# A change to a kernel

A Trainium2 kernel in raw Bass. Each change is traced through the code before it is run; then its result is given, and at the end why.

## The inputs

From the reference program:

~~~python
D_MODEL = 1024
BATCH = 1
SEQ = 512
DEPTH = 1
FOX_HEADS = 4
FOX_HEAD_DIM = D_MODEL // 16
RET_HEADS = 4
RET_HEAD_DIM = D_MODEL // 16
GDN_HEADS = 4
GDN_HEAD_DIM = D_MODEL // 8
FOX_WIDTH = FOX_HEADS * FOX_HEAD_DIM
RET_WIDTH = RET_HEADS * RET_HEAD_DIM
GDN_WIDTH = GDN_HEADS * GDN_HEAD_DIM
D_MIX = FOX_WIDTH + RET_WIDTH + GDN_WIDTH
Q_BLOCK = 128
RET_CHUNK = 128
GDN_CHUNK = 64
CONV_WIDTH = 4
RET_ANGLE_BASE = 10000.0
N_GROUPS = 4
EXPERTS_PER_GROUP = 8
TOP_K_EXPERTS = 2
EXPERT_FF = D_MODEL // 4
NORM_EPS = 1e-6
IN_SPLITS = (FOX_WIDTH, FOX_WIDTH, FOX_WIDTH, FOX_HEADS,
             RET_WIDTH, RET_WIDTH, RET_WIDTH, RET_WIDTH,
             GDN_WIDTH, GDN_WIDTH, GDN_WIDTH, GDN_WIDTH, GDN_HEADS, GDN_HEADS)
D_IN = sum(IN_SPLITS)
kernel_name = "hybrid_fox_retnet_gdn_hmoe"
F32 = jnp.float32
~~~

The reference program's inputs, by name, type and shape:

~~~text
x: float32 [1, 512, 1024]
norm1_w: float32 [1, 1024]
w_in: float32 [1, 1024, 3852]
fox_forget_bias: float32 [1, 4]
gdn_conv_w: float32 [1, 4, 1536]
gdn_a_log: float32 [1, 4]
gdn_dt_bias: float32 [1, 4]
gdn_norm_w: float32 [1, 128]
w_out: float32 [1, 1024, 1024]
norm2_w: float32 [1, 1024]
router_group_w: float32 [1, 1024, 4]
router_group_b: float32 [1, 4]
router_expert_w: float32 [1, 1024, 32]
router_expert_b: float32 [1, 4, 8]
expert_w1: float32 [1, 4, 8, 1024, 256]
expert_w3: float32 [1, 4, 8, 1024, 256]
expert_w2: float32 [1, 4, 8, 256, 1024]
final_norm_w: float32 [1024]
~~~

## The kernel

This version passes the check below. Parts that the changes do not touch are left out, as marked.

~~~python
from contextlib import ExitStack
import math
import numpy as np
import concourse.bass as bass
from concourse import mybir
F32 = mybir.dt.float32
F32R = mybir.dt.float32r
BF16 = mybir.dt.bfloat16
I32 = mybir.dt.int32
U32 = mybir.dt.uint32
ACT = mybir.ActivationFunctionType
ALU = mybir.AluOpType
AX_X = mybir.AxisListType.X
P = 128
# ... lines 15 to 19 left out
NH = 4
# ... lines 21 to 30 left out
LEVELS = 6
HB = P // 2
# ... lines 33 to 41 left out
GIDX = {g[1]: i for i, g in enumerate(GROUPS)}
# ... lines 43 to 53 left out
for _g, (_n, _i, _parts, _, _, _, _kind) in enumerate(GRANULES):
# ... lines 55 to 68 left out
for _i in range(LEVELS):
    AFTER[18 + _i].append(("lv", 0, _i))
# ... lines 71 to 73 left out
for _i in range(LEVELS - 1):
    AFTER[25 + _i].append(("lv", 1, _i))
AFTER[26].append(("silu",))
AFTER[29] += [("lv", 1, LEVELS - 1), ("fin", 1)]
FOX = [(u // T, u % T) for u in range(NH // 2 * T)]
# ... lines 79 to 82 left out
RS = {0: (0, 0), 1: (0, 2), 3: (2, 0), 4: (2, 2)}
RO = {2: (0, 1), 5: (2,), 6: (3,)}
MT = [4, 5, 6, 7, 2, 3]
PW = [S - j * P for j in range(T)]
POFF = [sum(PW[:j]) for j in range(T)]
def tensor_orders():
    a, b = [("par",)], [("xT", t, i) for t in range(T) for i in range(2)]
    for g in range(GR_IN):
        if g % 2 == 0:
            kind = GROUPS[g // 2][0]
            a += [("y", g // 2, n) for n in range(T if kind == "n" else 2)]
        for task in AFTER[g]:
            if task[0] == "vt":
                b.append(task)
            elif task[0] == "gcum":
                b.append(task)
            elif task[0] in ("ss", "ssT"):
                b.append(task)
            elif task[0] == "kt":
                b.append(task)
            elif task[0] == "prep":
                b += [(n, task[1]) for n in ("bB", "KK", "QK")]
            elif task[0] == "xt":
# ... lines 106 to 114 stand in the diff
                    b += [("wT", t), ("u0", t)]
    b += [("rT", i) for i in range(4)]
    for k in range(KSTEPS):
        if k < NFOX:
            a += [("fS", k, i) for i in range(2)]
        if 1 <= k <= NFOX:
            a += [("fT", k - 1, i) for i in range(2)]
        if k >= 2:
            a.append(("fO", k - 2))
        if k in WS:
            b.append(("wS", WS[k]))
        if k in OO:
            b.append(("o", OO[k]))
            if OO[k] < T - 1:
                b.append(("Sp", OO[k]))
        if k in RS:
            n, j0 = RS[k]
            b += [("rS", n + i, j) for j in (j0, j0 + 1) for i in range(2)]
        for n in RO.get(k, ()):
            b.append(("rO", n))
    b += [("mT", c) for c in MT]
    for n in range(NOUT):
        a += [("y", NIN + n, t) for t in range(T)]
# ... lines 138 to 154 left out
for _name, _n in [("ident", P), ("eps", 1), ("eps128", 1), ("ones", P), ("iota", CAP), ("tok1", T), ("thr", 8),
                  ("desc", NE), ("gdesc", NG), ("rankm", P), ("tri", P), ("strict", P), ("negmask", P), ("nM1", HB), ("id64", HB),
                  ("cos", T * 32), ("sin", T * 32), ("nM", (LEVELS - 1) * HB), ("dm", NH * S)]:
# ... lines 158 to 161 left out
def constant_table():
# ... lines 163 to 167 left out
    row, col = r[:, None], r[None, :]
    put("tri", row <= col)
    put("rankm", row < col)
    put("ident", row == col)
# ... lines 172 to 175 left out
    blk = row // HB * HB + np.arange(HB)[None, :]
    put("nM1", -((row % 2 == 0) & (blk == row + 1)).astype(np.float32))
    put("id64", row == blk)
    lv = []
    for n in range(LEVELS - 1):
        b = 2 << n
        lv.append(-((row // (2 * b) == blk // (2 * b)) & (row % (2 * b) >= b) & (blk % (2 * b) < b)).astype(np.float32))
    put("nM", np.stack(lv, 1))
# ... lines 184 to 202 left out
def build(nc, consts, x, n1w, w_in, foxb, convw, alog, dtb, gnw, w_out, n2w, rgw, rgb, rew, reb,
# ... lines 204 to 216 left out
    with ExitStack() as ctx:
        def at(name, shape, offset, dt=F32):
            return nc.alloc_sbuf_tensor_at(name, shape, dt, offset=BASE + offset)
        def sem(name):
            return ctx.enter_context(nc.semaphore(name))
        arena = ctx.enter_context(nc.sbuf_tensor("arena", [P, (229344 - BASE) // 4 - 16], F32))
        CT = at("CT", [P, NCONST], C0)
        def const(name, *dims):
            a, n = CONST[name]
            v = CT[:, a:a + n]
            return v if not dims else v.rearrange(dims[0], **dims[1])
        tri, ident, strict = const("tri"), const("ident"), const("strict")
        maskb = const("negmask").bitcast(BF16)
        ones, eps = const("ones"), const("eps")
        nM = const("nM", "p (l n) -> p l n", dict(l=LEVELS - 1))
        id64 = const("id64")
        dm = const("dm", "p (h n) -> p h n", dict(h=NH))
        cosT = const("cos", "p (t n) -> p t n", dict(t=T))
        sinT = const("sin", "p (t n) -> p t n", dict(t=T))
# ... lines 236 to 281 left out
        Nm, Xm, Um, Ym, Dm = (pair(n, i) for i, n in enumerate(("Nm", "Xm", "Um", "Ym", "Dm")))
        two = lambda a: a.rearrange("p (a b) n -> p a b n", a=2)
        gb01 = at("gb01", [P, 2, 2, 2, P], R9 + 12 * KB)
        gB = [gb01[:, 0], gb01[:, 1]] + [mix[:, 2 * i:2 * i + 2, 0:256].rearrange("p a (b n) -> p a b n", b=2) for i in range(2)]
        def compact(a, n):
            return a.rearrange("p h n -> p (h n)")[:, n * NH * HB:(n + 1) * NH * HB].rearrange("p (h n) -> p h n", h=NH)
        Xc, Uc, Yc = [compact(a, 0) for a in Xm], [compact(a, 1) for a in Xm], [compact(a, 0) for a in Ym]
        UP, DN = slice(0, HB), slice(HB, P)
# ... lines 290 to 311 left out
        az, e8, dd, sv, qv, hv = (sml(80 + 32 * i, 32).rearrange("p (t n) -> p t n", t=T) for i in range(6))
        eb, beta, gg, ea = sml(272, 16), sml(288, 16), sml(304, 16), sml(320, 4)
        cum = sml(336, 48)
        _, egc, tl, etl, bgc, sp8 = sml(384, 16), sml(400, 16), sml(416, 16), sml(432, 16), sml(448, 16), sml(464, 32)
        sp8 = sp8.rearrange("p (t n) -> p t n", t=T)
        lf, lfc = sml(496, 16), sml(608, 16)
        rowsG, rowsF = small[0:16, 640:768], small[0:16, 768:896]
        ssk, ssq, rks, br, bgr, etr = (sml(512 + 16 * i, 16) for i in range(6))
        pb = [ctx.enter_context(nc.psum_tensor(f"bank{i}", [P, 512], F32)) for i in range(8)]
        full = [sem(f"full{i}") for i in range(8)]
        free = [sem(f"free{i}") for i in range(8)]
        s_const = sem("s_const"); s_const2 = sem("s_const2"); s_n1 = sem("s_n1"); s_cw = sem("s_cw"); s_par = sem("s_par")
        s_x = [sem(f"s_x{t}") for t in range(T)]
        raw_full = [sem(f"raw_full{i}") for i in range(3)]
        whi_done = sem("whi_done"); wlo_done = sem("wlo_done"); half_used = sem("half_used")
        ssx_done = sem("ssx_done"); xn_done = sem("xn_done"); hhi_done = sem("hhi_done")
        act_self = sem("act_self"); dve_self = sem("dve_self"); pool_self = sem("pool_self")
        tap0_done = sem("tap0_done"); silu_done = sem("silu_done")
        z_in = sem("z_in"); gexp_in = sem("gexp_in"); gexp_done = sem("gexp_done"); gates_done = sem("gates_done")
        cum_done = sem("cum_done"); rows_done = sem("rows_done"); cexp_done = sem("cexp_done")
        vb_done = sem("vb_done"); s_bw = sem("s_bw"); s_cB = sem("s_cB"); s_gB = [sem(f"s_gB{t}") for t in range(T)]; xe_done = sem("xe_done")
        sq_done = sem("sq_done"); root_done = sem("root_done"); ss_read = sem("ss_read"); kt_done = sem("kt_done")
        d_raw = sem("d_raw"); d_exp = sem("d_exp"); ds_ready = sem("ds_ready")
        di_ready = sem("di_ready"); qg_ready = sem("qg_ready")
        uinit = sem("uinit")
        y_copied = sem("y_copied")
        rot_done = sem("rot_done")
        sx_ready = sem("sx_ready"); pe_ready = sem("pe_ready"); pf_ready = sem("pf_ready"); foxh_done = sem("foxh_done")
        zg_done = sem("zg_done"); sqr_done = sem("sqr_done"); ssr_done = sem("ssr_done"); rtr_done = sem("rtr_done")
        mixr_done = sem("mixr_done"); mixg_done = sem("mixg_done"); rk_done = sem("rk_done"); silu2_done = sem("silu2_done"); s_x2 = sem("s_x2in")
        s_out = sem("s_out")
        def psum(name):
            return pb[BANK[name][0]]
        def part(a, g):
            n, w = len(GRANULES[g][3]), GRANULES[g][5]
            if n == HK:
                return a[:, :, 0:w]
            return a.rearrange("p c n -> p (c n)")[:, 0:n * w].rearrange("p (c n) -> p c n", c=n)
        def out_chunks(n):
            c0, w = OUTB[n]
            return range(c0 // P, (c0 + w) // P)
        def vb4(name, r=slice(0, P)):
            return psum(name)[r, 0:NH * HB].rearrange("p (h n) -> p h n", h=NH)
        def wait_full(e, name):
            b, n = BANK[name]
            e.wait_ge(full[b], n + 1)
        def wait_read(e, name):
            b, n = BANK[name]
            e.wait_ge(free[b], n + 1)
        def release(ins, name):
            return ins.then_inc(free[BANK[name][0]], 1)
        tcol = {"v0": 8, "v1": 10, "k0": 4, "k1": 6, "q0": 0, "q1": 2}
        CONVN = {"v0": 0, "v1": 2, "k0": 4, "k1": 6, "q0": 8, "q1": 10}
# ... lines 365 to 423 left out
        s_rw = sem("s_rw"); ss2_done = sem("ss2_done"); s_h2d = sem("s_h2d")
        rf_done = sem("rf_done"); one_set = sem("one_set"); pass_done = sem("pass_done"); rw_ready = sem("rw_ready"); lg_used = sem("lg_used"); ssp_done = sem("ssp_done"); ssp_sum = sem("ssp_sum"); r2_done = sem("r2_done")
        rexp_in = sem("rexp_in"); rexp_done = sem("rexp_done")
        m_done = sem("m_done"); route_done = sem("route_done")
        slots_freed = sem("slots_freed")
        w1_full = [sem(f"w1_full{i}") for i in range(4)]
        w3_full = [sem(f"w3_full{i}") for i in range(3)]
        w2_full = [sem(f"w2_full{i}") for i in range(3)]
        sel_ready = sem("sel_ready"); idx_full = sem("idx_full"); idx_ready = sem("idx_ready"); gathered = [sem(f"gathered{i}") for i in range(3)]
        xt_full = sem("xt_full"); xt_ready = sem("xt_ready"); up_full = sem("up_full"); gate_full = sem("gate_full"); sa_ready = sem("sa_ready"); loop_self = sem("loop_self"); next_rank = sem("next_rank"); pool_step = sem("pool_step")
        hid_ready = sem("hid_ready"); ht_full = sem("ht_full"); ht_ready = sem("ht_ready")
        oyA = sem("oyA"); oyB = sem("oyB"); scattered = [sem(f"scattered{i}") for i in range(3)]; s_fn = sem("s_fn")
        s_y = [sem(f"s_y{t}") for t in range(T)]
        s_zero = sem("s_zero"); zero_set = sem("zero_set"); gw_ready = sem("gw_ready"); tok_ready = sem("tok_ready"); rows_half = sem("rows_half"); w1_half = sem("w1_half")
        selt_full = sem("selt_full"); last_full = sem("last_full"); yy_done = sem("yy_done")
        LAST = [(0, 1), (2, 3), (4, 7), (5, 6)]
        acc_done = sem("acc_done")
        ssf_done = sem("ssf_done"); fin_done = sem("fin_done")
# ... lines 442 to 460 left out
        def _(sp):
# ... lines 462 to 465 left out
            sp.dma_start(n1b[:, :], n1w[0:1, :].broadcast_to([P, D])).then_inc(s_n1, 16)
# ... lines 467 to 481 left out
            for dst, src in ((PDT[:, :], dtb[0:1, :].broadcast_to([P, 4])),
                             (PAL[:, :], alog[0:1, :].broadcast_to([P, 4])),
                             (PFB[:, :], foxb[0:1, :].broadcast_to([P, 4])),
                             (PRB[:, 0:NG], rgb[0:1, :].broadcast_to([P, NG])),
                             (PRB[:, NG:], reb.rearrange("a g e -> a (g e)").broadcast_to([P, NE])),
                             (PGN[:, :], gnw[0:1, :].broadcast_to([P, P]))):
# ... lines 488 to 492 left out
            def keys_in():
                for h in range(NH):
                    sp.dma_start(cB8[:, h, :].rearrange("p (t n) -> p t n", t=T),
                                 cbd.ap()[0:1].rearrange("o (t h) p -> o h t p", h=NH)[:, h].broadcast_to([P, T, P])
                                 ).then_inc(s_cB, 16)
            def rows_in(t):
                sp.dma_start(gB[t], cbd.ap()[1:2, NH * t:NH * (t + 1), :].rearrange("o (a b) n -> o a b n", a=2).broadcast_to([P, 2, 2, P])
# ... lines 500 to 583 left out
            sp.dma_start(fnb[:, :], fnw.rearrange("(a d) -> a d", a=1).broadcast_to([P, D])).then_inc(s_fn, 16)
# ... lines 585 to 593 left out
        def _(pe):
            order = {0: list(ORDER_A), 1: list(ORDER_B)}
            def begin(name):
                b, n = BANK[name]
                assert order[b // 4].pop(0) == name, name
                if n:
                    pe.wait_ge(free[b], n)
                return pb[b]
            def end(ins, name):
                ins.then_inc(full[BANK[name][0]], 1)
            def granule(g, ready=None, between=None):
# ... lines 605 to 607 left out
                for b in range(T if kind == "n" else 2):
# ... lines 609 to 611 left out
                    ps = begin(name) if at == 0 else psum(name)
# ... lines 613 to 615 left out
                    for c, kc in enumerate(chunks):
# ... lines 617 to 623 left out
                            o = ps[:, :]
                            terms = ((hi[:, c, ch], hHi[:, kc, :]), (hi[:, c, ch], hLo[:, kc, :]),
                                     (lo[:, c, ch], hHi[:, kc, :]))
                        for i, (l, r) in enumerate(terms):
                            m = pe.matmul(o, l, r, start=(at == 0 and c == 0 and i == 0),
                                          stop=(at == parts - 1 and kc == chunks[-1] and i == 2), skip_group_check=True)
                    if at == parts - 1:
                        end(m, name)
                    if at < parts - 1 and b == (T if kind == "n" else 2) - 1:
                        m.then_inc(half_used, 1)
                    if between is not None:
                        between(b)
            def four(name, f):
                ps = begin(name)
                for h in range(NH):
                    o = ps[:, h * P:(h + 1) * P]
                    m = f(h, o)
                end(m, name)
            def blocks(name, f, parts=(UP, DN)):
                ps = begin(name)
                for h in range(NH):
                    for r in parts:
                        m = f(h, r, ps[r, h * HB:(h + 1) * HB])
# ... lines 647 to 652 stand in the diff
                    pe.wait_ge(silu_done, h + 1)
                    four(k, lambda t, o: pe.transpose(o, vS[h % 2][:, t * P:(t + 1) * P], ident))
                elif k[0] == "gcum":
                    pe.wait_ge(gates_done, 1)
                    ps = begin(k)
                    mm(ps[:, 0:16], tri, gg)
                    mm(ps[:, 16:32], ones, gg)
                    pe.matmul(ps[:, 32:48], tri, lf, start=True, stop=False)
                    pe.matmul(ps[:, 32:48], ones, lfc, start=False, stop=True)
                    mm(ps[0:16, 64:192], gg, tri)
                    pe.matmul(ps[0:16, 192:320], lf, tri, start=True, stop=False)
                    end(pe.matmul(ps[0:16, 192:320], lfc, ones, start=False, stop=True), k)
                elif k[0] == "ss":
                    ps = begin(k)
                    for h in range(NH):
                        pe.wait_ge(sq_done, NH * k[1] + h + 1)
                        m = mm(ps[32 * h:32 * h + 32, :], ones[:, 0:32], nrm[NH * k[1] + h][:, :])
                    end(m, k)
                elif k[0] == "ssT":
                    wait_read(pe, ("ss", k[1]))
                    four(k, lambda t, o: pe.transpose(o, sst[:, t * P:(t + 1) * P], ident))
                elif k[0] == "kt":
                    h = k[1]
                    four(k, lambda t, o: pe.transpose(o, kT[:, h, t * P:(t + 1) * P], ident))
                elif k[0] == "prep":
# ... lines 678 to 709 stand in the diff
                    for i in range(2):
                        t = 2 * k[1] + i
                        wait_read(pe, ("Up", t, LEVELS - 1))
                        pe.wait_ge(kt_done, NH)
                        four(("wT", t), lambda h, o: mm(o, kbg[:, t, h, :], Um[i][:, h, :]))
                        four(("u0", t), lambda h, o: mm(o, Um[i][:, h, :], vb[:, t, h, :]))
            pe.wait_ge(s_const, 16)
            pe.wait_ge(s_cw, 16)
            name = ("par",)
            end(pe.transpose(begin(name)[:, 0:48], PW48[:, :], ident[0:48, 0:48]), name)
            def turn_tokens(t):
                pe.wait_ge(xn_done, t + 1)
                for i in range(2):
                    four(("xT", t, i), lambda c, o: pe.transpose(o, X0[:, t, (4 * i + c) * P:(4 * i + c + 1) * P], ident))
            turn_tokens(0)
            turn_tokens(1)
            for g in range(GR_IN):
                granule(g, between=lambda b: turn_tokens(b + 2) if g == 0 and b + 2 < T else None)
                for k in AFTER[g]:
                    task(k)
            for i in range(4):
                src = rq if i < 2 else rk
                pe.wait_ge(rot_done, 1 if i < 2 else 2)
                four(("rT", i), lambda t, o: pe.transpose(o, src[:, t, (i % 2) * P:(i % 2 + 1) * P], ident))
            pe.wait_ge(y_copied, 6)
            for k in range(KSTEPS):
                if k < NFOX:
                    pr, t = FOX[k]
                    w = (t + 1) * P
                    two = [begin(("fS", k, i)) for i in range(2)]
                    for i in range(2):
                        hp = slice(i * HD, (i + 1) * HD)
                        pe.matmul(two[i][:, 0:w], fqT[hp, pr, t * P:(t + 1) * P], fkT[hp, pr, 0:w], start=True, stop=False)
                    for i in range(2):
                        end(pe.matmul(two[i][:, t * P:w], maskb[:, P:2 * P], maskb[:, 0:P], start=False, stop=True), ("fS", k, i))
                if k in WS:
                    n = WS[k]
                    wait_read(pe, ("Sp", n - 1))
                    four(("wS", n), lambda h, o: mm(o, kbg[:, n, h, :], St[:, h, :]))
                if k in OO:
                    n = OO[k]
                    name = ("o", n)
                    ps = begin(name)
# ... lines 753 to 760 left out
                    end(m, name)
                    if n < T - 1:
                        four(("Sp", n), lambda h, o: mm(o, ktail[:, n, h, :], vb[:, n, h, :]))
                if k in RS:
# ... lines 765 to 767 left out
                    for j in (j0, j0 + 1):
                        pair_banks = [begin(("rS", n + i, j)) for i in range(2)]
                        for i in range(2):
                            hp = slice(i * HD, (i + 1) * HD)
                            end(mm(pair_banks[i][:, 0:PW[j]], rkT[hp, n // 2, j * P:(j + 1) * P], rqT[hp, n // 2, j * P:S]),
                                ("rS", n + i, j))
                for n in RO.get(k, ()):
                    name = ("rO", n)
                    ps = begin(name)
# ... lines 777 to 783 left out
                    end(m, name)
                if 1 <= k <= NFOX:
                    pr, t = FOX[k - 1]
                    for i in range(2):
                        name = ("fT", k - 1, i)
                        pe.wait_ge(pf_ready, 2 * k - 1 + i)
                        ps = begin(name)
                        for j in range(t + 1):
                            m = pe.transpose(ps[:, j * P:(j + 1) * P], Pf[(k - 1) % 2][i][:, j * P:(j + 1) * P], ident)
                        end(m, name)
                if k >= 2:
                    pr, t = FOX[k - 2]
# ... lines 796 to 798 left out
                    ps = begin(name)
                    for j in range(t + 1):
                        for i in range(2):
                            h = 2 * pr + i
                            m = pe.matmul(ps[i * HD:(i + 1) * HD, 0:P], fv[:, j, h * HD:(h + 1) * HD], PT[(k - 2) % 2][i][:, j, :],
                                          start=(j == 0), stop=(j == t), skip_group_check=True)
                    end(m, name)
            def attention_tile(b):
                wait_read(pe, ("fO", T + b))
            def turn_mixed(q):
                for c in QUARTERS[q]:
                    if c == 2:
                        pe.wait_ge(mixr_done, 1)
                    elif c >= 4:
                        pe.wait_ge(mixg_done, c - 3)
                    four(("mT", c), lambda t, o: pe.transpose(o, mix[:, t, c * P:(c + 1) * P], ident))
            for q, chunks in enumerate(QUARTERS):
# ... lines 816 to 821 left out
            def turn_x2(n, i):
# ... lines 823 to 825 left out
                four(("hT", c), lambda t, o: pe.transpose(o, x2[:, t, c * P:(c + 1) * P], ident))
            def logits(n, i):
                c = out_chunks(n)[i]
                ps = begin(("lg",)) if c == 0 else psum(("lg",))
# ... lines 830 to 836 left out
            def turn_last(t):
                wait_read(pe, ("y", NIN + NOUT - 1, t))
                for i, c in enumerate((KC - 2, KC - 1)):
                    name = ("hT", c) if t < T - 1 else ("hTl",)
                    ps = begin(name) if t == 0 or (t == T - 1 and i == 0) else psum(name)
                    at = t * P if t < T - 1 else i * P
                    m = pe.transpose(ps[:, at:at + P], x2[:, t, c * P:(c + 1) * P], ident)
                    if t == T - 2 or (t == T - 1 and i == 1):
                        end(m, name)
            def last_logits():
                for name, tiles, chunks in ((("hT", KC - 2), range(T - 1), (KC - 2,)), (("hT", KC - 1), range(T - 1), (KC - 1,)),
                                            (("hTl",), (T - 1,), (KC - 2, KC - 1))):
                    wait_read(pe, name)
                    for c in chunks:
                        for t in tiles:
                            m = pe.matmul(psum(("lg",))[:, t * (NG + NE):(t + 1) * (NG + NE)], x2T[:, c, t * P:(t + 1) * P],
                                          rw[:, c, :], start=False, stop=(c == KC - 1), skip_group_check=True)
                end(m, ("lg",))
            for n in range(1, NOUT):
                some = len(out_chunks(n - 1))
                granule(GR_IN + 2 * n + 2, between=lambda b: turn_x2(n - 1, b) if b < some else None)
                def pieces(b):
                    if b < some:
# ... lines 860 to 865 left out
            idb = ident.bitcast(BF16)
# ... lines 867 to 872 left out
            ps = begin(name)
            for t in range(T):
# ... lines 875 to 877 left out
                if t < T - 1:
                    pe.matmul(ps[:, (t + 1) * NE:T * NE], onesb[:, :],
                              Mb[:, t * NE:(t + 1) * NE].unsqueeze(1).broadcast_to([P, T - 1 - t, NE]),
# ... lines 881 to 884 left out
            end(m, name)
# ... lines 886 to 901 left out
            def turn(U, s, use):
                pe.wait_ge(gathered[s], use * 16 + 16)
                pe.wait_ge(xt_ready, 2 * U + 2)
                for c in range(KC):
                    m = pe.transpose(pb[1 + c // 4][:, (c % 4) * P:(c % 4 + 1) * P], xg[s][:, c * P:(c + 1) * P], ident)
# ... lines 907 to 924 left out
            def unit(p, u):
# ... lines 926 to 939 left out
                if u == PAIRS - 1:
                    pe.wait_ge(idx_ready, U + 2)
                    for t in range(T):
                        m = pe.transpose(pb[0][:, t * P:(t + 1) * P], sel[:, t, :, :].rearrange("p a n -> p (a n)"), ident)
# ... lines 944 to 956 left out
                for c in range(2):
                    m = pe.transpose(pb[4][:, c * P:(c + 1) * P], hid[:, c, :], ident)
# ... lines 959 to 974 left out
            for t in range(T):
                for i, b in enumerate(LAST[t]):
# ... lines 977 to 990 left out
        def _(act):
            cnt = [0]
            def link(ins):
                cnt[0] += 1
                ins.then_inc(act_self, 1)
                act.wait_ge(act_self, cnt[0])
# ... lines 997 to 1005 left out
            def high_part(t):
                for i in range(2):
                    name = ("xT", t, i)
                    wait_full(act, name)
                    act.activation(hHi[:, 4 * i:4 * i + 4, t * P:(t + 1) * P],
                                   psum(name)[:, :].rearrange("p (c n) -> p c n", n=P), ACT.Copy).then_inc(hhi_done, 1)
# ... lines 1012 to 1023 left out
            def evac(n):
                kind, what, _, w = GROUPS[n]
                if kind == "n":
                    for t in range(T):
                        name = ("y", n, t)
                        wait_full(act, name)
                        ps = psum(name)
# ... lines 1031 to 1034 left out
                        elif what == "zb":
                            cp(mix[:, t, GW + 260:D], ps[:, 0:252])
                            i = cp(GAB[:, t, :], ps[:, 252:260])
                        elif what == "za":
                            i = cp(mix[:, t, GW:GW + 260], ps[:, 0:260])
                        elif what == "rg":
# ... lines 1041 to 1046 left out
                elif what in ("fq", "fk"):
                    for b in range(2):
                        name = ("y", n, b)
                        wait_full(act, name)
                        release(act.activation((fqT if what == "fq" else fkT)[:, b, :], psum(name)[:, :], ACT.Copy), name)
                    act.wait_ge(free[BANK[name][0]], BANK[name][1] + 1)
                    act.sem_inc(y_copied, 1)
                else:
                    for b in range(2):
# ... lines 1056 to 1061 left out
                        act.activation(cacc[i % 2][:, :], psum(name)[:, :], ACT.Copy,
# ... lines 1063 to 1079 left out
            def task(k):
                if k[0] == "evac":
                    evac(k[1])
                elif k[0] == "gates":
# ... lines 1084 to 1087 left out
                elif k[0] == "gcum":
# ... lines 1089 to 1092 left out
                elif k[0] == "ssT" and k[1] == 1:
                    act.wait_ge(ss_read, 2)
                    act.activation(rks, ssk, ACT.Sqrt, bias=eps)
                    act.activation(rqs[:, :], ssq, ACT.Sqrt, scale=float(P), bias=const("eps128")).then_inc(root_done, 1)
                elif k[0] == "decx":
# ... lines 1098 to 1102 left out
                elif k[0] == "xt":
                    for t in (2 * k[1], 2 * k[1] + 1):
                        name = ("XT", t)
                        wait_full(act, name)
                        release(act.activation(Xc[t % 2], vb4(name), ACT.Copy), name)
                elif k[0] == "silu":
# ... lines 1109 to 1111 left out
                elif k[0] == "lv" and k[2]:
                    for i in range(2):
                        name = ("UT", 2 * k[1] + i, k[2])
                        wait_full(act, name)
                        if k[2] < LEVELS - 1:
                            release(act.activation(Uc[i], vb4(name), ACT.Copy), name)
                        else:
                            act.activation(Um[i][UP, :, UP], vb4(name, UP), ACT.Copy)
                            release(act.activation(Um[i][DN, :, DN], vb4(name, DN), ACT.Copy), name)
                elif k[0] == "fin":
                    for t in (2 * k[1], 2 * k[1] + 1):
                        for name, dst, sc in ((("wT", t), kbg, -1.0), (("u0", t), vb, 1.0)):
                            wait_full(act, name)
                            j = act.activation(dst[:, t, :, :], psum(name)[:, :].rearrange("p (h n) -> p h n", h=NH),
# ... lines 1126 to 1137 left out
            for i in range(4):
                name = ("rT", i)
                wait_full(act, name)
                release(act.activation((rqT if i < 2 else rkT)[:, i % 2, :], psum(name)[:, :], ACT.Copy), name)
            for k in range(KSTEPS):
                if k < NFOX:
                    pr, t = FOX[k]
# ... lines 1145 to 1152 left out
                if k in OO:
# ... lines 1154 to 1156 left out
                    j = act.activation(kbg[:, n, :, :], psum(name)[:, :].rearrange("p (h n) -> p h n", h=NH), ACT.Copy)
                    release(j, name)
                for n in RO.get(k, ()):
                    name = ("rO", n)
                    wait_full(act, name)
                    j = act.activation(oret[:, :, n * HD:(n + 1) * HD],
                                       psum(name)[:, 0:T * HD].rearrange("p (t n) -> p t n", t=T), ACT.Copy)
                    release(j, name)
                if 1 <= k <= NFOX:
                    pr, t = FOX[k - 1]
                    for i in range(2):
# ... lines 1168 to 1171 left out
                        j = act.activation(PT[(k - 1) % 2][i][:, 0:t + 1, :],
                                           psum(name)[:, 0:(t + 1) * P].rearrange("p (j n) -> p j n", n=P), ACT.Copy)
                        release(j, name)
                if k >= 2:
                    pr, t = FOX[k - 2]
                    name = ("fO", k - 2)
                    wait_full(act, name)
                    act.activation(hHi[:, pr, t * P:(t + 1) * P], psum(name)[:, 0:P], ACT.Copy).then_inc(foxh_done, 1)
# ... lines 1180 to 1184 left out
            for q, chunks in enumerate(QUARTERS[1:]):
                for c in chunks:
                    name = ("mT", c)
                    wait_full(act, name)
                    act.activation(hHi[:, c, :], psum(name)[:, :], ACT.Copy).then_inc(hhi_done, 1)
                weight_high(act, GR_IN + 2 + q)
            weight_high(act, GR_IN + 5)
            def squares_and_columns(n):
                for t in range(T):
# ... lines 1194 to 1197 left out
                    if n == NOUT - 1 and t == T - 2:
                        name = ("hT", KC - 2)
                        wait_full(act, name)
                        release(act.activation(x2T[:, KC - 2, 0:3 * P], psum(name)[:, 0:3 * P], ACT.Copy), name)
                if n == NOUT - 1:
                    act.sem_inc(ssp_done, 1)
                for c in () if n == NOUT - 1 else out_chunks(n):
                    name = ("hT", c)
                    wait_full(act, name)
                    release(act.activation(x2T[:, c, :], psum(name)[:, :], ACT.Copy), name)
# ... lines 1208 to 1248 left out
        def _(pool):
            cnt = [0]
            def link(ins):
                cnt[0] += 1
                ins.then_inc(pool_self, 1)
                pool.wait_ge(pool_self, cnt[0])
# ... lines 1255 to 1258 left out
            def bc(m):
                return m.unsqueeze(1).broadcast_to([P, NH, P])
            weight_low(0)
            weight_low(1)
            def task(k):
                if k[0] == "prep":
# ... lines 1265 to 1267 left out
                    if t >= 2:
                        wait_read(pool, ("Up", t - 2, LEVELS - 1))
# ... lines 1270 to 1273 left out
                elif k == ("decx", 0):
                    masked(0)
                    masked(1)
                elif k == ("evac", GIDX["rv"]):
                    rotary(rq, 1)
                elif k == ("evac", GIDX["za"]):
# ... lines 1280 to 1285 left out
            def rotary(r, n):
# ... lines 1287 to 1289 left out
                co = cosT.unsqueeze(2).broadcast_to([P, T, NH, 32])
                si = sinT.unsqueeze(2).broadcast_to([P, T, NH, 32])
                if n == 2:
                    pool.wait_ge(rot_done, 1)
# ... lines 1294 to 1298 left out
                pool.tensor_tensor(t2, rtmp[2][:, :, :, :], rtmp[3][:, :, :, :], ALU.add).then_inc(rot_done, 1)
# ... lines 1300 to 1317 left out
            for g in range(GR_IN, GR - 2):
                weight_low(g + 2)
                if g == GR_IN + 2:
                    pool.wait_ge(s_rw, 48)
                    pool.tensor_tensor(rw[:, :, :], rw[:, :, :], n2p[:, :].unsqueeze(2).broadcast_to([P, KC, NG + NE]),
# ... lines 1323 to 1359 left out
        def _(dve):
            cnt = [0]
            def link(ins):
                cnt[0] += 1
                ins.then_inc(dve_self, 1)
                dve.wait_ge(dve_self, cnt[0])
            def v4(name):
                return psum(name)[:, :].rearrange("p (h n) -> p h n", h=NH)
            dve.memset(rs[0:1, 0:1], 1.0).then_inc(one_set, 1)
            dve.memset(zt[:, :], 0.0).then_inc(zero_set, 1)
            for i in range(2):
                dve.memset(Um[i][DN, :, UP], 0.0)
# ... lines 1372 to 1379 left out
            def token_low(t):
                for i in range(2):
# ... lines 1382 to 1385 left out
                    j = dve.tensor_tensor(hLo[:, cs, tk], psum(name)[:, :].rearrange("p (c n) -> p c n", n=P),
# ... lines 1387 to 1396 left out
            def evac(n):
# ... lines 1398 to 1400 left out
                for b in range(2):
# ... lines 1402 to 1406 left out
                    for s in (1, 2, 3):
                        j = dve.scalar_tensor_tensor(out=a[:, s:S], in0=psum(name)[:, 0:S - s],
# ... lines 1409 to 1413 left out
            def gates():
# ... lines 1415 to 1417 left out
                dtv = PDT[:, :].unsqueeze(1).broadcast_to([P, T, 4])
                fbv = PFB[:, :].unsqueeze(1).broadcast_to([P, T, 4])
# ... lines 1420 to 1437 left out
                link(dve.tensor_tensor(t3(gg), sp8[:, :, 0:4], ea.unsqueeze(1).broadcast_to([P, T, 4]), ALU.mult))
# ... lines 1439 to 1444 left out
            def task(k):
                if k[0] == "evac":
                    evac(k[1])
                elif k[0] == "gates":
                    gates()
                elif k[0] == "gcum":
                    wait_full(dve, k)
                    dve.tensor_copy(cum, psum(k)[:, 0:48]).then_inc(cum_done, 1)
                    dve.tensor_copy(rowsG, psum(k)[0:16, 64:192])
                    dve.tensor_scalar(rowsF, psum(k)[0:16, 192:320], -float(HD ** 0.5), None, ALU.mult).then_inc(rows_done, 1)
# ... lines 1455 to 1460 left out
                elif k[0] == "vt":
# ... lines 1462 to 1464 left out
                    bv = beta.rearrange("p (t n) -> p t n", t=T)[:, :, h:h + 1].broadcast_to([P, T, P])
# ... lines 1466 to 1468 left out
                elif k[0] == "ss":
# ... lines 1470 to 1472 left out
                    release(dve.tensor_copy(sst[:, :], psum(k)[:, :]), k)
                elif k[0] == "ssT":
                    wait_full(dve, k)
                    cols = psum(k)[:, :].rearrange("p (t h n) -> p t h n", h=NH, n=32)[:, :, :, 0]
# ... lines 1477 to 1479 left out
                    if k[1]:
# ... lines 1481 to 1483 left out
                        dve.tensor_tensor(br, beta, rks, ALU.mult)
# ... lines 1485 to 1487 left out
                elif k[0] == "ktv":
# ... lines 1489 to 1493 left out
                    f = lambda a: a.rearrange("p (t n) -> p t n", t=T)[:, :, h:h + 1].broadcast_to([P, T, P])
# ... lines 1495 to 1498 left out
                elif k[0] == "dec":
# ... lines 1500 to 1503 left out
                                              cum[:, 4 * t + h:4 * t + h + 1], 0.0, ALU.subtract, ALU.min)
                    j.then_inc(d_raw, 1)
                elif k[0] == "prep":
                    t = k[1]
                    i = t % 2
                    dve.wait_ge(ds_ready, t + 1)
                    wait_full(dve, ("KK", t))
                    for h in range(NH):
                        j = dve.scalar_tensor_tensor(out=Nm[i][:, h, :], in0=psum(("KK", t))[:, h * P:(h + 1) * P],
                                                     scalar=rks[:, 4 * t + h:4 * t + h + 1], in1=Ym[i][:, h, :],
                                                     op0=ALU.mult, op1=ALU.mult)
                    release(j, ("KK", t))
                    b, n = BANK[("KK", t)]
                    dve.wait_ge(free[b], n + 1)
                    wait_full(dve, ("bB", t))
                    release(dve.tensor_tensor(Nm[i][:, :, :], Nm[i][:, :, :], v4(("bB", t)), ALU.mult), ("bB", t))
                    dve.wait_ge(di_ready, t + 1)
                    wait_full(dve, ("QK", t))
                    for h in range(NH):
                        j = dve.scalar_tensor_tensor(out=attnT[:, t, h, :], in0=psum(("QK", t))[:, h * P:(h + 1) * P],
                                                     scalar=rks[:, 4 * t + h:4 * t + h + 1], in1=Dm[i][:, h, :],
                                                     op0=ALU.mult, op1=ALU.mult)
# ... lines 1526 to 1534 stand in the diff
                    if lv < LEVELS - 1:
                        mask = nM[:, lv, :].unsqueeze(1).broadcast_to([P, NH, HB])
                        for op, out, in1 in (("Y", Yc, [mask, mask]), ("Xp", Xc, Xc)):
                            for i in range(2):
                                name = (op, 2 * pr + i, lv)
                                wait_full(dve, name)
                                release(dve.tensor_tensor(out[i], vb4(name), in1[i], ALU.mult if op == "Y" else ALU.add), name)
                    else:
                        for i in range(2):
                            name = ("Y", 2 * pr + i, lv)
                            wait_full(dve, name)
                            release(dve.tensor_scalar(Yc[i][DN, :, :], vb4(name, DN), -1.0, None, ALU.mult), name)
                        for i in range(2):
                            name = ("Up", 2 * pr + i, lv)
                            wait_full(dve, name)
                            release(dve.tensor_copy(Um[i][UP, :, DN], vb4(name, UP)), name)
            for g in range(GR_IN):
                for k in AFTER[g]:
                    task(k)
            for k in range(KSTEPS):
                if k < NFOX:
                    pr, t = FOX[k]
                    w = (t + 1) * P
                    for i in range(2):
# ... lines 1559 to 1561 left out
                        if u == 0:
                            dve.wait_ge(s_cB, 16 * NH)
                            dve.wait_ge(rot_done, 2)
                        if k >= 2:
                            dve.wait_ge(pe_ready, u - 3)
                        j = dve.tensor_tensor_reduce(out=Sx[k % 2][i][:, 0:w], in0=psum(name)[:, 0:w], in1=cB8[:, 2 * pr + i, 0:w],
# ... lines 1568 to 1578 left out
                if k in OO and OO[k] < T - 1:
# ... lines 1580 to 1584 left out
                    else:
                        for h in range(NH):
                            j = dve.scalar_tensor_tensor(out=St[:, h, :], in0=St[:, h, :],
                                                         scalar=egl[:, 4 * n + h:4 * n + h + 1],
                                                         in1=psum(name)[:, h * P:(h + 1) * P],
                                                         op0=ALU.mult, op1=ALU.add)
                    release(j, name)
                if k in RS:
                    n0, j0 = RS[k]
                    for jj in (j0, j0 + 1):
                        for n in (n0, n0 + 1):
# ... lines 1596 to 1599 left out
                            release(dve.tensor_tensor(retP[n % 2][:, POFF[jj]:POFF[jj] + PW[jj]], psum(name)[:, 0:PW[jj]],
# ... lines 1601 to 1605 left out
                if k < NFOX:
                    pr, t = FOX[k]
# ... lines 1608 to 1614 left out
                if k >= 2:
                    pr, t = FOX[k - 2]
# ... lines 1617 to 1619 left out
                    release(dve.tensor_tensor(hLo[:, pr, tk], psum(name)[:, 0:P], hHi[:, pr, tk].bitcast(F32), ALU.subtract), name)
# ... lines 1621 to 1640 left out
            def low_part(c):
                name = ("mT", c)
                dve.wait_ge(hhi_done, 2 * T + MT.index(c) + 1)
                release(dve.tensor_tensor(hLo[:, c, :], psum(name)[:, :], hHi[:, c, :].bitcast(F32), ALU.subtract), name)
# ... lines 1645 to 1660 left out
            dve.tensor_copy(rankb[:, :], const("rankm"))
            dve.tensor_copy(onesb[:, :], ones)
            dve.wait_ge(s_x2, 16 * T)
            for n in range(NOUT):
                for t in range(T):
# ... lines 1666 to 1668 left out
                    release(dve.tensor_tensor(xs, psum(name)[:, 0:OUTB[n][1]], xs, ALU.add), name)
# ... lines 1670 to 1673 left out
            release(dve.tensor_copy(x2T[:, KC - 1, 0:3 * P], psum(name)[:, 0:3 * P]), name)
            name = ("hTl",)
            wait_full(dve, name)
            release(dve.tensor_copy(x2T[:, KC - 2:, 3 * P:], psum(name)[:, 0:2 * P].rearrange("p (c n) -> p c n", n=P)), name)
# ... lines 1678 to 1684 left out
            for t in range(T):
                j = dve.scalar_tensor_tensor(out=LG[:, t, :], in0=psum(name)[:, t * (NG + NE):(t + 1) * (NG + NE)],
                                             scalar=r2[:, t:t + 1], in1=PRB[:, :], op0=ALU.mult, op1=ALU.add)
            link(j)
            def top(src, desc, mx_, one, scratch, n):
                b = lambda a: a.unsqueeze(2).broadcast_to([P, T, n])
                link(dve.tensor_reduce(mx_, src, AX_X, ALU.max))
                link(dve.tensor_tensor(scratch, src, b(mx_), ALU.is_equal))
                link(dve.tensor_tensor(scratch, scratch, desc.unsqueeze(1).broadcast_to([P, T, n]), ALU.mult))
# ... lines 1694 to 1696 left out
            top(gl, const("gdesc"), gm, goh, ge, NG)
            dve.tensor_tensor(gd, gl, gm.unsqueeze(2).broadcast_to([P, T, NG]), ALU.subtract).then_inc(rexp_in, 1)
            link(dve.tensor_scalar(pen, goh, -1.0, -NEG, ALU.add, ALU.mult))
            link(dve.tensor_tensor(ml.rearrange("p t (g e) -> p t g e", g=NG), el.rearrange("p t (g e) -> p t g e", g=NG),
                                   pen.unsqueeze(3).broadcast_to([P, T, NG, EG]), ALU.add))
            top(ml, const("desc"), m1, oh1, t32, NE)
            link(dve.scalar_tensor_tensor(out=ml, in0=oh1, scalar=3 * NEG, in1=ml, op0=ALU.mult, op1=ALU.add))
            top(ml, const("desc"), m2, oh2, t32, NE)
# ... lines 1705 to 1710 left out
            link(dve.tensor_tensor(rank, psum(name)[:, 0:T * NE].rearrange("p (t n) -> p t n", t=T), t32, ALU.add))
            def token_columns():
                dve.tensor_copy(TG[:, :, :, 1], r2.unsqueeze(2).broadcast_to([P, T, PAIRS]))
                b1 = const("tok1").unsqueeze(2).broadcast_to([P, T, NE])
# ... lines 1715 to 1718 left out
            def passes_needed():
                link(dve.tensor_reduce(cmax, psum(("rank",))[:, T * NE:(T + 1) * NE], AX_X, ALU.max))
                link(dve.tensor_scalar(t8, const("thr"), cmax, None, ALU.is_lt))
# ... lines 1722 to 1732 left out
            def gate_columns():
                h1, h2 = (a.rearrange("p t (a u) -> p t a u", a=2) for a in (oh1, oh2))
                g0, g1 = (g.unsqueeze(2).broadcast_to([P, T, PAIRS]) for g in (gate0, gate1))
# ... lines 1736 to 1741 left out
            def one_hots(U, q, rows=sel):
# ... lines 1743 to 1746 left out
                it = const("iota").unsqueeze(1).broadcast_to([P, 2 * T, CAP]).rearrange("p (t e) n -> p t e n", t=T)
                dve.tensor_tensor(rows[:, :, :, :], it, ev.broadcast_to([P, T, 2, CAP]), ALU.is_equal).then_inc(sel_ready, 1)
# ... lines 1749 to 1758 left out
            def turned(U):
                dve.wait_ge(xt_full, U + 2)
                dve.wait_ge(up_full, U + 1)
                dve.tensor_tensor(xT[:, 4:8, :], pb[2][:, :].rearrange("p (c n) -> p c n", n=P),
                                  n2p[:, 4:8].unsqueeze(2).broadcast_to([P, HK, P]), ALU.mult).then_inc(xt_ready, 1)
# ... lines 1764 to 1766 left out
            def unit(p, u):
# ... lines 1768 to 1786 left out
                for i, done in enumerate((oyA, oyB)):
# ... lines 1788 to 1823 left out
            for t in range(T):
# ... lines 1825 to 1830 left out
                for i, b in enumerate(LAST[t]):
# ... lines 1832 to 1841 left out
def kernel(**inputs):
# ... lines 1843 to 1857 left out
    for i, (shape, dtype) in enumerate(_OUTS):
# ... lines 1859 to 1863 left out
~~~

## The check

Each version is built for the chip and then run in the instruction-level simulator with its race detector on. The run must end, and the outputs must be finite and agree with the reference within bounds. A version can fail by a data race, a semaphore race, a deadlock, NaN or inf, wrong values, a read of memory that it has not written, or a refusal by the build. The simulator fills memory that was never written with NaN and refuses most reads of bytes that still belong to an earlier tile.

## Change 1, to the kernel above

~~~diff
--- before.py
+++ after.py
@@ -106,9 +106,8 @@
                 b += [("XT", 2 * task[1]), ("XT", 2 * task[1] + 1)]
             elif task[0] == "lv":
                 _, pr, lv = task
-                b += [("Y", 2 * pr, lv), ("Y", 2 * pr + 1, lv)]
-                if lv:
-                    b += [("UT", 2 * pr, lv), ("UT", 2 * pr + 1, lv)]
+                y, u = ([(n, 2 * pr, lv), (n, 2 * pr + 1, lv)] for n in ("Y", "UT"))
+                b += y if lv == 0 else y + u if lv == LEVELS - 1 else u + y
                 b += [("Xp" if lv < LEVELS - 1 else "Up", 2 * pr + i, lv) for i in range(2)]
             elif task[0] == "fin":
                 for t in (2 * task[1], 2 * task[1] + 1):
@@ -647,6 +646,20 @@
                 end(m, name)
             def mm(o, l, r):
                 return pe.matmul(o, l, r, start=True, stop=True)
+            HALVES = (UP, DN)
+            CROSSED = [(q, b, i) for q in range(NH // 2) for b, i in ((0, 0), (1, 1), (0, 1), (1, 0))]
+            def crossed(name, f, to_rows):
+                ps = begin(name)
+                for q, b, i in CROSSED:
+                    h, u = 2 * q + i, 2 * q + b
+                    o = ps[HALVES[b], h * HB:(h + 1) * HB] if to_rows else ps[HALVES[i], u * HB:(u + 1) * HB]
+                    m = f(h, u, HALVES[b], HALVES[i], o)
+                end(m, name)
+            def turned_pairs(name, a):
+                ps = begin(name)
+                for q in range(NH // 2):
+                    m = pe.transpose(ps[:, q * P:(q + 1) * P], a[:, 2 * q:2 * q + 2, :].rearrange("p b n -> p (b n)"), ident)
+                end(m, name)
             def task(k):
                 if k[0] == "vt":
                     h = k[1]
@@ -678,32 +691,35 @@
                     t = k[1]
                     tk = slice(t * P, (t + 1) * P)
                     pe.wait_ge(rk_done, 1)
-                    four(("bB", t), lambda h, o: mm(o, br[:, 4 * t + h:4 * t + h + 1].broadcast_to([P, P]), ident))
+                    four(("bB", t), lambda h, o: pe.transpose(o, br[:, 4 * t + h:4 * t + h + 1].broadcast_to([P, P]), ident))
                     four(("KK", t), lambda h, o: mm(o, kT[:, h, tk], kT[:, h, tk]))
                     four(("QK", t), lambda h, o: mm(o, kT[:, h, tk], qT[:, h, tk]))
                 elif k[0] == "xt":
                     for t in (2 * k[1], 2 * k[1] + 1):
                         pe.wait_ge(uinit, t + 1)
-                        blocks(("XT", t), lambda h, r, o: mm(o, Uc[t % 2][r, h, :], id64[r, :]))
+                        turned_pairs(("XT", t), Uc[t % 2])
                 elif k[0] == "lv":
                     _, pr, lv = k
                     for i in range(2):
                         t = 2 * pr + i
                         wait_read(pe, ("Xp", t, lv - 1) if lv else ("XT", t))
-                        if lv < LEVELS - 1:
-                            blocks(("Y", t, lv), lambda h, r, o: mm(o, Nm[i][r, h, r], Xc[i][r, h, :]))
+                        if lv == LEVELS - 1:
+                            blocks(("Y", t, lv), lambda h, r, o: mm(o, Nm[i][UP, h, DN], Xc[i][UP, h, :]), (DN,))
+                        elif lv:
+                            turned_pairs(("UT", t, lv), Xc[i])
+                    for i in range(2):
+                        t = 2 * pr + i
+                        if lv == LEVELS - 1:
+                            blocks(("UT", t, lv), lambda h, r, o: mm(o, Xc[i][r, h, :], id64[r, :]))
                         else:
-                            blocks(("Y", t, lv), lambda h, r, o: mm(o, Nm[i][UP, h, DN], Xc[i][UP, h, :]), (DN,))
-                    if lv:
-                        for i in range(2):
-                            blocks(("UT", 2 * pr + i, lv), lambda h, r, o: mm(o, Xc[i][r, h, :], id64[r, :]))
+                            crossed(("Y", t, lv), lambda h, u, b, e, o: mm(o, Nm[i][b, h, b], Xc[i][b, h, :]), False)
                     for i in range(2):
                         t = 2 * pr + i
                         wait_read(pe, ("Y", t, lv))
                         if lv:
                             wait_read(pe, ("UT", t, lv))
                         if lv < LEVELS - 1:
-                            blocks(("Xp", t, lv), lambda h, r, o: mm(o, Uc[i][r, h, :], Yc[i][r, h, :]))
+                            crossed(("Xp", t, lv), lambda h, u, b, e, o: mm(o, Uc[i][e, u, :], Yc[i][e, u, :]), True)
                         else:
                             blocks(("Up", t, lv), lambda h, r, o: mm(o, Yc[i][DN, h, :], Um[i][DN, h, DN]), (UP,))
                 elif k[0] == "fin":
@@ -1526,9 +1542,11 @@
                     release(j, ("QK", t))
                     b, n = BANK[("bB", t)]
                     dve.wait_ge(free[b], n + 1)
-                    half = lambda m, r: m[r, :].unsqueeze(1).broadcast_to([HB, NH, HB])
-                    dve.tensor_tensor(Yc[i][UP, :, :], Nm[i][UP, :, UP], half(const("nM1"), UP), ALU.mult)
-                    link(dve.tensor_tensor(Yc[i][DN, :, :], Nm[i][DN, :, DN], half(const("nM1"), DN), ALU.mult))
+                    for e, to in enumerate((UP, DN)):
+                        for c, r in enumerate((UP, DN)):
+                            j = dve.tensor_tensor(Yc[i][to, c::2, :], Nm[i][r, e::2, r],
+                                                  const("nM1")[r, :].unsqueeze(1).broadcast_to([HB, NH // 2, HB]), ALU.mult)
+                    link(j)
                     dve.tensor_tensor(Uc[i], Yc[i], id64.unsqueeze(1).broadcast_to([P, NH, HB]), ALU.add).then_inc(uinit, 1)
                 elif k[0] == "lv":
                     _, pr, lv = k
~~~

### Trace

1. The hunks, in order.
- `tensor_orders`: the `b` list puts `UT` before `Y` at levels 1 to 4. Levels 0 and 5 keep their order. This touches `BANK`, `full` and `free` of banks 4 to 7.
- New TensorE helpers: `crossed` issues eight 64×64 matmuls into one bank; `turned_pairs` issues two 128×128 transposes into columns 0:256.
- TensorE tasks: `bB` becomes a transpose; `XT` and the middle `UT` use `turned_pairs`; `Y` and `Xp` below level 5 use `crossed`.
- VectorE `prep`: four `tensor_tensor` writes into `Yc[i][to, c::2, :]` replace two.

2. Does `assert order[b // 4].pop(0) == name` still hold? With `LEVELS = 6`:
- Level 0: the first loop only waits on `XT`, the second begins `Y, Y`, then `Xp, Xp`. The list gives `y`, then `Xp`.
- Level 3: `UT, UT, Y, Y, Xp, Xp` against `u + y`, then `Xp`.
- Level 5: `Y, Y, UT, UT, Up, Up` against `y + u`, then `Up`.
All three agree.

3. Can the new order deadlock? The lines that build `BANK` are left out. Whatever bank a name gets, `begin` waits on `free[b] >= n`. `UT` is released by ScalarE after `wait_full(act, name)`, `Y` and `Xp` by VectorE after `wait_full(dve, name)`. ScalarE takes `UT` for i = 0, 1 and VectorE takes `Y0, Y1, Xp0, Xp1`, which is TensorE's order for each reader. Each release needs only a `full` that TensorE raises before `wait_read(pe, ("Y", t, lv))`. No cycle forms, and every name keeps one `end` and one `release`.

4. Layout of the first `Uc`. `Yc[i][to, c::2, :]` receives `Nm[i][r, e::2, r]` times `nM1[r]`, shapes [64, 2, 64] on both sides. So half `e`, slot 2q+c holds diagonal block c of head 2q+e. The pairs (e, c) cover both halves and slots 0 to 3, so `Yc` is fully written before the add. `id64` is `row == blk`, the identity in each half, so the add is right in this crossed layout. Both SBUF inputs start at partition `r.start`, one quadrant; only the output moves, for (e, c) = (0, 1) and (1, 0). The Trainium skill, "VectorE: DVE Perf Modes", restricts the start of two SBUF inputs and treats the output's start quadrant as a separate quantity. `link(j)` waits on the last of the four before `Uc[i]` is formed.

5. `turned_pairs(("XT", t), Uc)`. For q = 0 the input is 128 partitions by slots 0:2, 128 contiguous columns. Output partition (c, n), column (e, p) takes input partition (e, p), column (c, n). Half c, slot 2q+e then holds block c of head 2q+e transposed: the row layout that the old `blocks` gave `Xc`. q = 1 fills columns 128:256, so `vb4(name)` reads 256 written columns. The same helper on `Xc[i]` at levels 1 to 4 goes from row layout to crossed, the layout of step 4. `pe.wait_ge(uinit, t + 1)` and `wait_read(pe, ("Xp", t, lv - 1))` still stand before these reads.

6. Values of `crossed`. For `Y`, (q, b, i) = (0, 0, 1): h = 1, u = 0, `Nm[UP, 1, UP]` with `Xc[UP, 1]` into `ps[DN, 0:64]`: block 0 of head 1 in half 1, slot 0, crossed. The last entry (1, 1, 0): h = 2, u = 3, block 1 of head 2 into `ps[UP, 192:256]`. Is the mask blind to the half? The largest `2 * b` is 2·(2<<4) = 64, so `nM` repeats in both halves. For `Xp`, (0, 0, 1) reads `Uc[DN, 0]` and `Yc[DN, 0]` and writes `ps[UP, 64:128]`, block 0 of head 1 in row layout, where `Xc` is added. Level 5 reads only `Nm`, `Xc`, `Um` and the `Yc[DN]` it rewrites itself. Every matmul has `start=True, stop=True`, so nothing accumulates. The arithmetic is the old one.

7. `bB`. The transpose of `br[:, col]` broadcast to [128, 128] gives `out[m, n] = br[n]`, equal to the old `lhsT.T @ ident`. Input in SBUF, output in PSUM, `rk_done` still waited. The declaration of `small` is left out.

8. Write-after-read on SBUF with `UT` first. ScalarE overwrites `Uc[i]` after `full` of `UT`; its last readers are the `Xp` matmuls of the level before. VectorE rewrites `Xc[i]` after `full` of `Xp`, later than the `UT` and `Y` readers. The Trainium skill, "TensorE: Matmul & The Clock Gate", states that matmuls start and end in program order, so the increment on the last one covers the earlier readers. These close.

9. Neighbours on TensorE inside `crossed`. The row tile follows the start partition of the operands, the column tile that of the output. The old `blocks` paired rows `UP` with output `UP` and rows `DN` with output `DN`, and at level 5 used one row tile per bank, so each quadrant of a bank had one row tile. New `Y` sequence for q = 0, as rows → output:
- (0,0): `UP` → `ps[UP, 0:64]`
- (1,1): `DN` → `ps[DN, 64:128]`
- (0,1): `UP` → `ps[DN, 0:64]`
- (1,0): `DN` → `ps[UP, 64:128]`
Then q = 1 opens with `UP` → `ps[UP, 128:192]`. The second and third matmuls are adjacent, come from different row tiles, and write partitions 64 to 127 of the same bank. The fourth and fifth do so on partitions 0 to 63. Is anything between them? The loop holds only `m = f(...)`; the single semaphore is `end(m, name)` after the eighth. Program order of start and end does not exclude overlap: matmuls on different row tiles run concurrently. The Trainium skill, "PSUM — Partial Sum Buffer", states that different row tiles cannot use one bank at the same time, that software must synchronise them, and that two such writes into one bank × quadrant raise the collision error. Disjoint columns do not help. The printed `fS` and `rS` code gives its two row tiles separate banks; `crossed` has one `ps`.

10. The same for `Xp`: `UP`→`UP`, `DN`→`DN`, `DN`→`UP`, `UP`→`DN`. The first and third share quadrants 0 and 1 from different row tiles, the second and fourth share quadrants 2 and 3, again with no wait. This comes later than `("Y", 0, 0)`.

11. Weighing. Order list, waits, layouts and values close in steps 2 to 8, and no space grows. The open fault is the unordered pair of TensorE writes of step 9, present on every schedule and first met in `crossed(("Y", 0, 0))`, second and third matmul. Whether the race detector models row-tile collisions, the Trainium skill does not say; if it treats TensorE as plainly ordered, the values would agree and the run would pass. The forecast is a PSUM bank conflict.

Verdict before the run: it fails with a data race (chance of passing: 36 in 100).

### Result

The version failed with a data race.

~~~text
PsumBankConflict: PSUM bank conflict (core 0): PE WRITE(bank5) and the earlier PE WRITE(bank5) both use PSUM bank 5, partitions 64-95, and nothing orders them: the earlier instruction is PE instruction #742 and engine PE is only synchronized with PE instructions through #740. PSUM collision: two Tensor Engine matmuls from different row tiles (stationary operands at SBUF partitions 64 and 0, tiling mode 64x64) write the same PSUM bank quadrant (partitions 64-127 and 64-127) without ordering. The PE array runs different row tiles of one tiling mode concurrently; on trn2 this is NRT error 1004 (PSUM_COLLISION) at 4 or more fp32 columns per matmul and silently wrong sums at 1-2 columns.
Prior Instruction I-1364 :  PE Matmult out=[dt.float32@bank5_set+32832:[[512, 64], [1, 64]]] in=[dt.float32@Xm0_112_set+32832:[[512, 64], [1, 64]], dt.float32@Nm0_110_set+32960:[[512, 64], [1, 64]]] start_tensor_calc=True stop_tensor_calc=True tile_size=(64, 64) tile_position=(64, 64) 
Current Instruction I-1365 :  PE Matmult out=[dt.float32@bank5_set+32768:[[512, 64], [1, 64]]] in=[dt.float32@Xm0_112_set+64:[[512, 64], [1, 64]], dt.float32@Nm0_110_set+128:[[512, 64], [1, 64]]] start_tensor_calc=True stop_tensor_calc=True tile_size=(64, 64) tile_position=(0, 64) 
~~~

## Trying a fix

Step 9 already found this. Instructions I-1364 and I-1365 (PE instruction #742 and the one after it) are its second and third matmuls of `crossed(("Y", 0, 0))`: row tiles 64 and 0, both into bank5, partitions 64-127. A repair has to wait for completion between the row tiles; step 10's `Xp` needs it too.

~~~diff
--- before.py
+++ after.py
@@ -335,5 +335,5 @@
         uinit = sem("uinit")
         y_copied = sem("y_copied")
-        rot_done = sem("rot_done")
+        rot_done = sem("rot_done"); crossed_half = sem("crossed_half")
         sx_ready = sem("sx_ready"); pe_ready = sem("pe_ready"); pf_ready = sem("pf_ready"); foxh_done = sem("foxh_done")
         zg_done = sem("zg_done"); sqr_done = sem("sqr_done"); ssr_done = sem("ssr_done"); rtr_done = sem("rtr_done")
@@ -648,8 +648,13 @@
                 return pe.matmul(o, l, r, start=True, stop=True)
             HALVES = (UP, DN)
-            CROSSED = [(q, b, i) for q in range(NH // 2) for b, i in ((0, 0), (1, 1), (0, 1), (1, 0))]
+            CROSSED = [(q, b, b ^ swap) for swap in range(2) for q in range(NH // 2) for b in range(2)]
+            handed = [0]
             def crossed(name, f, to_rows):
                 ps = begin(name)
-                for q, b, i in CROSSED:
+                for at, (q, b, i) in enumerate(CROSSED):
+                    if at == len(CROSSED) // 2:
+                        handed[0] += 1
+                        m.then_inc(crossed_half, 1)
+                        pe.wait_ge(crossed_half, handed[0])
                     h, u = 2 * q + i, 2 * q + b
                     o = ps[HALVES[b], h * HB:(h + 1) * HB] if to_rows else ps[HALVES[i], u * HB:(u + 1) * HB]
~~~

The first four matmuls keep rows and output in one half, as `blocks` did. The wait on the fourth covers all four, since matmuls complete in order; then the last four swap halves, one row tile per quadrant. Both `Y` and `Xp` pass through it. The increment after each wait is ordered behind it, so the counts, 40 in all, are safe. One semaphore is added to the list. A fault hidden later, such as in the `bB` transpose, is the main risk. Chance of passing: 85 in 100.

The patched version passed the check.

The pass bears out the cause. The wait orders the two row tiles in `Y` and `Xp` alike, so the patch cures the fault and keeps the layouts, transposes and order list, though the patched version was not run on a chip. It gives up overlap between the two halves of each `crossed` call. `Xp` shares the helper, so its conflict was never tested alone. A wait is not the only repair, as the text before the run has it: giving the two row tiles separate banks, as the `fS` and `rS` code does, would keep them apart too. No other printed place needs mending.

## Why change 1 failed

The deciding rule is in the message and in the Trainium skill, "PSUM — Partial Sum Buffer": software must order TensorE writes from different row tiles of one tiling mode into one bank × quadrant. Before the change each such `blocks` call gave each quadrant one row tile. At 64 columns a chip would raise the error too. The skill also quotes vendor wording that bars two row tiles from a whole bank; the patched version still overlaps them across quadrants.

The trace in hindsight. Step 9 decided it, and the result settles step 11's doubt: the detector models row-tile collisions.

Step 9, "at level 5 used one row tile per bank", is false for `UT`: that `blocks` call takes the default `parts=(UP, DN)`, two row tiles on separate quadrants; only `Y` and `Up` use one. Step 6, "Level 5 reads only `Nm`, `Xc`, `Um` and the `Yc[DN]`", omits `id64`. Step 3, "Each release needs only a `full` that TensorE raises before `wait_read(pe, ("Y", t, lv))`", holds for `UT` and `Y` but not for `Xp`, whose `full` is raised after that wait; no cycle follows, since those waits need only the releases of `Y` and `UT`. None of these affects the finding.

Step 10's `Xp` conflict was never reported, the run stopping first; the patched version orders those writes too. Steps 3 and 7 rested on the left-out `BANK` and `small` lines.

To carry over. When a change lets matmuls from different row tiles write one PSUM bank, list row tile and output quadrants for each matmul into the bank. Check that a wait on a completion semaphore or an explicit drain separates any two row tiles of one tiling mode that share a quadrant, even at disjoint columns, or give them separate banks.
